# A change to a kernel

A Trainium2 kernel in Tile. Each change is traced through the code before it is run; then its result is given, and at the end why.

## The inputs

From the reference program:

~~~python
D_MODEL = 2048
BATCH = 1
SEQ = 256
DEPTH = 2
CONV_CH = D_MODEL // 2
CONV_WIDTH = 31
NSA_HEADS = 16
NSA_HEAD_DIM = 64
NSA_KV_GROUPS = 4
NSA_HPG = NSA_HEADS // NSA_KV_GROUPS
NSA_Q = NSA_HEADS * NSA_HEAD_DIM
NSA_KV = NSA_KV_GROUPS * NSA_HEAD_DIM
CMP_STRIDE = 16
CMP_BLOCK = 2 * CMP_STRIDE
CMP_HIDDEN = 256
SLC_BLOCK = 64
SLC_TOPK = 16
WINDOW = 512
Q_BLOCK = 128
FORCE_SCORE = 1.0e3
MIX_WIDTH = CONV_CH + NSA_Q
EVEN_SPLITS = (2 * CONV_CH, NSA_Q, NSA_KV, NSA_KV, NSA_KV, NSA_KV, NSA_KV, NSA_KV, 3 * NSA_HEADS)
EVEN_IN = 2 * CONV_CH + NSA_Q + 6 * NSA_KV + 3 * NSA_HEADS
HG_HEADS = 16
HG_DK = 128
HG_DV = D_MODEL // HG_HEADS
HG_CHUNK = 64
ODD_SPLITS = (HG_HEADS * HG_DK, HG_HEADS * HG_DK, HG_HEADS * HG_DV, HG_HEADS * HG_DV)
ODD_IN = 2 * HG_HEADS * HG_DK + 2 * HG_HEADS * HG_DV
FFN_HIDDEN = ((8 * D_MODEL // 3 + 255) // 256) * 256
N_EVEN = (DEPTH + 1) // 2
N_ODD = DEPTH // 2
EPS = 1e-6
TINY = 1e-30
_drawn_inputs = setup_inputs
def setup_inputs(seed: int = 0) -> dict:
    key = jax.random.key(seed)
    ks = jax.random.split(key, 20)
    dh = NSA_HEAD_DIM
    def nrm(k, shape, scale):
        return jax.random.normal(k, shape, jnp.float32) * scale
    return {
        "x": nrm(ks[0], (BATCH, SEQ, D_MODEL), 1.0),
        "norm_w": 1.0 + nrm(ks[1], (DEPTH, 2, D_MODEL), 0.02),
        "final_norm_w": 1.0 + nrm(ks[2], (D_MODEL,), 0.02),
        "ev_w_in": nrm(ks[3], (N_EVEN, D_MODEL, EVEN_IN), D_MODEL ** -0.5),
        "ev_conv_w": nrm(ks[4], (N_EVEN, CONV_WIDTH, 1, CONV_CH), CONV_WIDTH ** -0.5),
        "ev_conv_b": nrm(ks[5], (N_EVEN, CONV_CH), 0.02),
        "ev_conv_ln_w": 1.0 + nrm(ks[6], (N_EVEN, CONV_CH), 0.02),
        "ev_conv_ln_b": nrm(ks[7], (N_EVEN, CONV_CH), 0.02),
        "ev_cmp_pos": nrm(ks[8], (N_EVEN, 2, CMP_BLOCK, dh), 0.1),
        "ev_cmp_w1": nrm(ks[9], (N_EVEN, 2, CMP_BLOCK * dh, CMP_HIDDEN), (CMP_BLOCK * dh) ** -0.5),
        "ev_cmp_b1": nrm(ks[10], (N_EVEN, 2, CMP_HIDDEN), 0.02),
        "ev_cmp_w2": nrm(ks[11], (N_EVEN, 2, CMP_HIDDEN, dh), CMP_HIDDEN ** -0.5),
        "ev_cmp_b2": nrm(ks[12], (N_EVEN, 2, dh), 0.02),
        "ev_w_out": nrm(ks[13], (N_EVEN, MIX_WIDTH, D_MODEL), MIX_WIDTH ** -0.5),
        "od_w_in": nrm(ks[14], (N_ODD, D_MODEL, ODD_IN), D_MODEL ** -0.5),
        "od_lb_gamma": nrm(ks[15], (DEPTH, HG_HEADS * HG_DK), 0.5),
        "od_gnorm_w": 1.0 + nrm(ks[16], (N_ODD, HG_HEADS * HG_DV), 0.02),
        "od_w_out": nrm(ks[17], (N_ODD, HG_HEADS * HG_DV, D_MODEL), (HG_HEADS * HG_DV) ** -0.5),
        "ffn_w_gu": nrm(ks[18], (DEPTH, D_MODEL, 2 * FFN_HIDDEN), D_MODEL ** -0.5),
        "ffn_w_down": nrm(ks[19], (DEPTH, FFN_HIDDEN, D_MODEL), FFN_HIDDEN ** -0.5),
    }
def setup_inputs(seed=0):
    import zlib
    import numpy as np
    out = dict(_drawn_inputs(seed))
    spreads = {}
    factors = {'final_norm_w': 2.765,
     'ev_conv_ln_w': 3.846,
     'ev_conv_ln_b': 4.551,
     'ev_cmp_b1': 8.0,
     'ev_cmp_b2': 5.024,
     'od_gnorm_w': 6.31}
    for name, (base, spread) in spreads.items():
        noise = np.random.default_rng([zlib.crc32(name.encode()), seed]).standard_normal(out[name].shape)
        drawn = base * np.exp(spread * noise) if base else spread * noise
        out[name] = __import__('jax').numpy.asarray(drawn.astype(out[name].dtype))
    for name, factor in factors.items():
        out[name] = (out[name] * factor).astype(out[name].dtype)
    return out
~~~

## The kernel

This version passes the check below. Parts that the changes do not touch are left out, as marked.

~~~python
from contextlib import ExitStack
import numpy as np
import concourse.bacc as bacc
import concourse.bass as bass
import concourse.tile as tile
from concourse import mybir
from concourse.bass_utils import run_bass_kernel_spmd
F32 = mybir.dt.float32
F32R = mybir.dt.float32r
I32 = mybir.dt.int32
U8 = mybir.dt.uint8
AF = mybir.ActivationFunctionType
ALU = mybir.AluOpType
AX = mybir.AxisListType
S = 256
# ... lines 16 to 32 left out
    ("gamma", 32),
    ("b2k", 1),
    ("pos", 32),
    ("convw", 248),
    ("b2v", 64),
    ("qscale", 8),
    ("slope", 16),
    ("w2k", 256),
    ("w2v", 128),
    ("T0", 128),
    ("T1", 256),
    ("Tc", 32),
    ("cmask", 32),
    ("hmask", 400),
)
def _offsets(cols):
    out, at = {}, 0
    for name, n in cols:
        out[name] = (at, n)
        at += n
    return out, at
OFF_A, NA = _offsets(COLS_A)
OFF_B, NB = _offsets(COLS_B)
class Net:
    def __init__(self, ctx, tc, a):
        self.ctx, self.tc, self.nc, self.a = ctx, tc, tc.nc, a
        pool = lambda name, bufs=1, **kw: ctx.enter_context(tc.tile_pool(name=name, bufs=bufs, **kw))
        self.fix = pool("fix")
# ... lines 61 to 72 stand in the diff
        return f"{base}_{self.n}"
    def tile(self, pool, shape, tag, dtype=F32, bufs=None):
        return pool.tile(shape, dtype, tag=tag, name=self.nm(tag), bufs=bufs)
    def t256(self, tag, bufs=None):
        return self.tile(self.tp, [128, S], tag, bufs=bufs)
    def mx(self):
        return self.tile(self.ps_mx, [128, 512], "mx")
    def ca(self, name):
        o, n = OFF_A[name]
        return self.cst_a[:, o : o + n]
    def cb(self, name):
        o, n = OFF_B[name]
        return self.cst_b[:, o : o + n]
    def rest(self):
        pass
    def in_order(self):
        self.traced = len(self.nc.cur_bb.bb.instructions)
        self.newest = None
    def keep(self):
        new = self.nc.cur_bb.bb.instructions[self.traced :]
        self.traced += len(new)
        for ins in new:
            if ins.engine != mybir.EngineType.PE:
                continue
            if self.newest is not None:
                info = mybir.DependencyInfo(mybir.DependencyClass.NoSync, mybir.DependencyReason.DATA)
                self.tc.add_manual_dep(ins, self.newest, info, reason="in order")
            self.newest = ins.name
    def quarter(self, tag, shape=(128, 4, 2, S), dtype=F32R):
        return self.tile(self.act, list(shape), tag, dtype, bufs=1)
# ... lines 103 to 107 left out
            nc.vector.tensor_sub(lo, src, hi.bitcast(F32))
        else:
            nc.scalar.activation(hi, src, AF.Copy, scale=scale)
            nc.vector.scalar_tensor_tensor(lo, src, scale, hi.bitcast(F32), op0=ALU.mult, op1=ALU.subtract)
    def rsqrt(self, y, v, tag):
        nc = self.nc
        shape = list(v.shape)
        nc.vector.tensor_scalar(y.bitcast(I32), v.bitcast(I32), -0.5, 1597463007.0, op0=ALU.mult, op1=ALU.add)
        for _ in range(3):
            q = self.tile(self.tp, shape, tag + "q", bufs=2)
            nc.vector.tensor_mul(q, y, y)
            nc.vector.scalar_tensor_tensor(q, q, -0.5, v, op0=ALU.mult, op1=ALU.mult)
            nc.vector.scalar_tensor_tensor(y, q, 1.5, y, op0=ALU.add, op1=ALU.mult)
    def inv_rms(self, sums, n):
        nc = self.nc
        v = self.tile(self.tp, [128, 2], "rs_v", bufs=2)
        nc.vector.tensor_scalar(v, sums, 1.0 / n, EPS, op0=ALU.mult, op1=ALU.add)
        tok = self.tile(self.tp, [128, 2], "rs_tok", bufs=2)
        self.rsqrt(tok, v, "rs")
        diag = self.t256("rs_diag", bufs=1)
        for tb in range(2):
            nc.vector.tensor_scalar(
                diag[:, tb * 128 : tb * 128 + 128], self.ca("ident"), tok[:, tb : tb + 1], None, op0=ALU.mult
            )
        pb = self.mx()
        nc.tensor.matmul(pb[:, :S], self.ones, diag, start=True, stop=True)
        bc = self.t256("rs_bc", bufs=2)
        nc.scalar.copy(bc, pb[:, :S])
# ... lines 136 to 152 stand in the diff
                    hi = self.tile(self.wp, [128, 1024], "whi", F32R)
                    lo = self.tile(self.wp, [128, 1024], "wlo", F32R)
                m = nu * ncols
                rs = raw[:, u * ncols : u * ncols + m]
                self.lo_count += 1
                eng = nc.gpsimd if self.lo_pool[self.lo_count % len(self.lo_pool)] else nc.vector
                with self.tc.high_priority(offset=300):
                    nc.scalar.activation(hi[:, :m], rs, AF.Copy)
                    eng.tensor_sub(lo[:, :m], rs, hi[:, :m].bitcast(F32))
                hv = hi[:, :m].rearrange("p (k n) -> p k n", k=nu)
                lv = lo[:, :m].rearrange("p (k n) -> p k n", k=nu)
                yield k + u, nu, hv, lv
                u += nu
            k += nr
    def w_job(self, w, nkt, src, evac, joint=False, ncols=256):
        nc = self.nc
        widths = [min(128, ncols - c) for c in range(0, ncols, 128)]
        ps = [self.tile(self.ps_acc, [128, 512], "acc") for _ in widths]
        for k0, nu, hi, lo in self.units(w, nkt, ncols):
            last = k0 + nu == nkt
            for nt, m in enumerate(widths):
                c = slice(nt * 128, nt * 128 + m)
                o = ps[nt][:m]
                for i in range(nu):
                    k = k0 + i
                    a = src(k)
                    both = a.rearrange("p h t -> p (h t)")
                    h, l = hi[:, i, c], lo[:, i, c]
                    first, end = k == 0, k == nkt - 1
                    if joint:
                        nc.tensor.matmul(o[:, :S], h, a[:, 0, :], start=first, stop=False)
                        nc.tensor.matmul(o[:, :S], h, a[:, 1, :], start=False, stop=False)
                        nc.tensor.matmul(o[:, :S], l, a[:, 0, :], start=False, stop=end)
                    elif end:
                        nc.tensor.matmul(o[:, S:], l, a[:, 0, :], start=False, stop=False)
                        nc.tensor.matmul(o, h, both, start=first, stop=True)
                    else:
                        nc.tensor.matmul(o, h, both, start=first, stop=False)
                        nc.tensor.matmul(o[:, S:], l, a[:, 0, :], start=False, stop=False)
                if last:
                    with self.tc.high_priority(offset=600):
                        evac(nt, ps[nt])
                if joint and nt + 1 < len(widths):
                    yield
            yield
    def x_job(self, w, nkt, ncols, src, evac):
        nc = self.nc
        ps = [self.tile(self.ps_acc, [128, 512], "acc") for _ in range(2)]
        for k0, nu, hi, lo in self.units(w, nkt, ncols):
            last = k0 + nu == nkt
            for tb in range(2):
                t = slice(tb * 128, tb * 128 + 128)
                for i in range(nu):
                    k = k0 + i
                    o = ps[tb][:, :ncols]
                    nc.tensor.matmul(o, src(k)[:, 0, t], hi[:, i, :], start=(k == 0), stop=False)
                    nc.tensor.matmul(o, src(k)[:, 0, t], lo[:, i, :], start=False, stop=False)
                    nc.tensor.matmul(o, src(k)[:, 1, t], hi[:, i, :], start=False, stop=(k == nkt - 1))
                if last:
                    with self.tc.high_priority(offset=600):
                        evac(tb, ps[tb])
            yield
    def half_job(self, w, nkt, ncols, src, evac, keep):
        nc = self.nc
        have = []
        for tb in range(2):
            o = self.tile(self.ps_acc, [128, 512], "acc")[:, :ncols]
            t = slice(tb * 128, tb * 128 + 128)
            for k0, nu, hi, lo in have if tb else self.units(w, nkt, ncols, keep):
                if tb == 0:
                    have.append((k0, nu, hi, lo))
                for i in range(nu):
# ... lines 225 to 227 left out
                    nc.tensor.matmul(o, src(k)[:, 1, t], hi[:, i, :], start=False, stop=(k == nkt - 1))
                if k0 + nu == nkt:
                    with self.tc.high_priority(offset=600):
                        evac(tb, o)
                yield
    def drive(self, jobs, background=(), until=1.0):
        total = sum(n for n, _ in jobs) * until
        bg, done, i = list(background), 0, 0
        for _, g in jobs:
            for _ in g:
                i += 1
                upto = min(len(bg), int(len(bg) * i / total + 1e-6))
                while done < upto:
                    bg[done]()
                    done += 1
                if self.traced is not None:
                    self.keep()
        while done < len(bg):
            bg[done]()
            done += 1
    def total(self, ps):
        nc = self.nc
        c = self.t256("e_c")
        nc.scalar.copy(c, ps[:, S:])
        s = self.t256("e_s")
        nc.vector.tensor_add(s, ps[:, :S], c)
        return s
    def scaled(self, ps, tag="e_u", bufs=None):
        s = self.total(ps)
        u = self.t256(tag, bufs)
# ... lines 258 to 269 left out
    def turn_norm(self, c, w, xhl):
        nc = self.nc
        for f2 in range(4 * c, 4 * c + 4, 2):
            pt = self.mx()
            for i in range(4):
                f, tb = f2 + i // 2, i % 2
                x = self.x[:, tb, f * 128 : f * 128 + 128]
                nc.tensor.transpose(pt[:, i * 128 : i * 128 + 128], x, self.ca("ident"))
            for i in range(2):
                f = f2 + i
                self.split(xhl(f), pt[:, i * 256 : i * 256 + 256], w[:, f : f + 1])
# ... lines 281 to 302 left out
    def ffn(self, wgu, wdn, xhl, final, keep=None):
        nc = self.nc
        chunk = 0
        for s, (h0, nh) in enumerate(SLABS):
            mhl = self.quarters("mhl")
            jobs = []
            for p in range(nh // 2):
                gates = [None, None]
                def evac_a(nt, ps, gates=gates):
                    u = self.scaled(ps)
                    g = self.t256("f_g", bufs=4)
                    nc.scalar.activation(g, u, AF.Silu)
                    gates[nt] = g
                def evac_b(nt, ps, gates=gates, p=p):
                    u = self.scaled(ps)
                    h = self.t256("f_h", bufs=2)
                    nc.vector.tensor_mul(h, gates[nt], u)
                    self.split(mhl(2 * p + nt), h)
                jobs.append((4, self.w_job(wgu[chunk], KD, xhl, evac_a)))
                jobs.append((4, self.w_job(wgu[chunk + 1], KD, xhl, evac_b)))
                chunk += 2
            if s == 0:
                self.drive(jobs[:1], [self.norm_done], until=0.25)
                jobs = jobs[1:]
            self.drive(jobs)
            last = s == len(SLABS) - 1
            jobs = []
            for c in range(4):
# ... lines 331 to 334 left out
                if last and c == 3 and keep is not None:
                    jobs.append((nh, self.half_job(wdn[s][c], nh, 512, mhl, evac_d, keep)))
                else:
                    jobs.append((nh // 2, self.x_job(wdn[s][c], nh, 512, mhl, evac_d)))
            self.drive(jobs)
    def even(self, xhl, start, sums):
# ... lines 341 to 345 left out
        cin = self.tile(cv, [128, 8, PAD + S], "cin")
        cy = self.tile(cv, [128, 8, S], "cy")
# ... lines 348 to 351 left out
        def scaled(ps):
            u = self.t256("e_u")
            nc.vector.tensor_mul(u, ps[:, :S], self.bc)
            return u
        def job(c, evac, n=8):
            return (n, self.w_job(wi[c], KD, xhl, evac, joint=True))
        def evac_g(i):
            def f(nt, ps):
                g = self.t256("f_g", bufs=4)
                nc.scalar.activation(g, scaled(ps), AF.Sigmoid)
                nc.gpsimd.tensor_mul(g, g, self.bc)
                gates[2 * i + nt] = g
            return f
        def evac_a(i):
            def f(nt, ps):
                j = 2 * i + nt
                nc.vector.tensor_mul(cin[:, j, PAD:], ps[:, :S], gates[j])
            return f
        def conv_steps(i):
            st = {}
            def tap(b, t):
# ... lines 373 to 376 left out
                x, y = cin[:, j, t : t + S], st["y"][:, b]
# ... lines 378 to 383 left out
        def conv_job(i):
            return [job(2 * i, evac_g(i)), job(2 * i + 1, evac_a(i))]
        conv = [st for i in range(4) for st in conv_steps(i)]
        def ln_steps():
            st = {}
            w, b = self.cb("lnw"), self.cb("lnb")
            four = lambda t: t.unsqueeze(1).to_broadcast([128, 4, S])
            def mean(j0, j1):
                if j0 == 0:
                    st["m"] = self.mx()[:, :S]
                    six = self.t256("e_s")
# ... lines 395 to 401 left out
            def center(h):
                y = cy[:, 4 * h : 4 * h + 4]
                nc.vector.tensor_sub(y, y, four(st["m"]))
                q = st[h] = self.quarter(f"mhl{h}", (128, 4, S), F32)
                nc.scalar.activation(q, y, AF.Square)
                nc.vector.tensor_add(q[:, 0:2], q[:, 0:2], q[:, 2:4])
            def var():
                v = self.mx()[:, :S]
                for j in range(4):
                    nc.tensor.matmul(v, self.mean1024, st[j // 2][:, j % 2], start=(j == 0), stop=(j == 3))
                st["v"] = self.t256("rs_diag", bufs=1)
                nc.vector.tensor_scalar(st["v"], v, EPS, None, op0=ALU.add)
                st["r"] = self.t256("rs_bc", bufs=2)
            def root():
                self.rsqrt(st["r"], st["v"], "ln")
            def out(h):
                y = cy[:, 4 * h : 4 * h + 4]
                nc.vector.tensor_mul(y, y, four(st["r"]))
                for j in range(4 * h, 4 * h + 4):
                    nc.scalar.activation(cy[:, j], cy[:, j], AF.Silu, scale=w[:, j : j + 1], bias=b[:, j : j + 1])
# ... lines 422 to 428 left out
            rest = [self.rest]
            return [lambda: mean(0, 6)], (
                [lambda: mean(6, 8)] + two(center) + rest * 2 + [var, root] + two(out) + rest + two(parts)
            )
        kt = [self.tile(ep, [128, 2, 2, S], f"kt{P}", F32R) for P in range(2)]
        vt = [self.tile(ep, [128, 512], f"vt{tb}") for tb in range(2)]
        gt = self.tile(ep, [128, 2, 48], "gt")
        kc = [self.tile(ep, [128, 2, S], f"kc{kv}") for kv in range(2)]
# ... lines 437 to 440 left out
        def evac_k(br):
            def f(nt, ps):
                parts(kt[nt][:, 0, br], kt[nt][:, 1, br], scaled(ps))
# ... lines 444 to 446 left out
        def evac_gate(nt, ps):
            u = self.t256("e_u")
            nc.vector.tensor_mul(u[:48], ps[:48, :S], self.bc[:48])
            g = self.t256("f_g", bufs=4)
            nc.scalar.activation(g[:48], u[:48], AF.Sigmoid)
            self.gate_rows = g
        def turn_gates():
            pt = self.mx()
            for tb in range(2):
                nc.tensor.transpose(
                    pt[:, tb * 48 : tb * 48 + 48], self.gate_rows[:48, tb * 128 : tb * 128 + 128], self.ca("ident")[:48, :48]
                )
            nc.vector.tensor_copy(gt.rearrange("p b n -> p (b n)"), pt[:, :96])
        def evac_q(P, i):
            def f(nt, ps):
                j = 2 * i + nt
                if j == 0:
                    qs.append(self.quarter(f"mhl{2 + P}"))
                u = scaled(ps)
                sc = self.cb("qscale")[:, P * 4 + j : P * 4 + j + 1]
                self.split(qs[P][:, j], u, sc)
            return f
        def evac_c(kv):
            def f(nt, ps):
                nc.vector.tensor_mul(kc[kv][:, nt, :], ps[:, :S], self.bc)
            return f
        self.vbd = self.tile(ep, [128, 4, 4, 64], "vbd")
# ... lines 474 to 487 stand in the diff
        self.lo_pool = (0, 1, 1, 1)
        self.drive(
            conv_job(1)
            + conv_job(2)
            + conv_job(3)
            + [job(8, evac_k(0)), job(9, evac_k(1))]
            + [(8, self.x_job(a["ev_v"], KD, 512, xhl, evac_v))]
            + [(1, self.w_job(a["ev_gate"], KD, xhl, evac_gate, joint=True, ncols=48))]
            + [job(12 + i, evac_q(0, i)) for i in range(2)],
            conv[:-20] + ln_first + conv[-20:],
            until=0.98,
        )
        self.lo_pool = (0,)
        self.in_order()
        self.drive(
            [job(14 + i, evac_q(1, i)) for i in range(2)] + [job(10, evac_c(0)), job(11, evac_c(1))],
            ln_rest + [turn_gates],
            until=0.8,
        )
        cv_ctx.close()
        ns = self.ns = ns_ctx.enter_context(self.tc.tile_pool(name="ns", bufs=2))
        sums = []
        def both(P):
            def get():
                if not sums:
                    sums.append(self.quarter("xhl2", (128, 8, S), F32))
                return sums[0][:, 4 * P : 4 * P + 4]
# ... lines 515 to 531 left out
        for i in range(11):
            for late, k in ((3, "values"), (2, "turn0"), (2, "turn1"), (1, "weigh"), (0, "scores0"), (0, "scores1")):
                if 0 <= i - late < 8:
                    P, j = divmod(i - late, 4)
                    heads.append(lambda f=attn[P][0][k], j=j: f(j))
            if i < 3:
                heads += [self.rest] * 2
        first, other = heads[:40] + [self.rest], self.compress_steps(kc) + attn[0][1] + [self.rest] * 2
        def spread(x, y):
            at = [((i + 0.5) / len(z), f) for z in (x, y) for i, f in enumerate(z)]
            return [f for _, f in sorted(at, key=lambda t: t[0])]
        self.drive(out_jobs(0, 8), spread(first, other) + [self.rest] * 2)
        self.drive(out_jobs(8, 12), spread(heads[40:], attn[1][1][:-1]) + [self.rest] + attn[1][1][-1:], until=0.9)
# ... lines 545 to 548 left out
        self.drive(out_jobs(12, 16, xhl2))
# ... lines 550 to 552 left out
    def compress_steps(self, kc):
        nc, a = self.nc, self.a
        st = {}
        def gather(kv):
            t = kc[kv]
            mem = self.quarter(f"xhl{kv}", (128, 2 * S + KD * 60), F32)
            st["u", kv] = u = mem[:, 0 : 2 * S].rearrange("p (a t) -> p a t", a=2)
            st["f", kv] = mem[:, 2 * S :].rearrange("p (j g n) -> p j g n", j=KD, g=2)
            nc.scalar.dma_start(u[0:64], t[64:128])
            nc.scalar.dma_start(u[64:128], t[0:64])
        def blocks(kv, par):
            f, r = st["f", kv], slice(par * 64, par * 64 + 64)
            pos = self.cb("pos")[:, kv * 16 : kv * 16 + 16]
            for gp in range(2):
                src = kc[kv] if par == gp else st["u", kv]
                for nt in range(2):
                    v = src[r, nt, :].rearrange("p (n j two) -> p j n two", j=8, two=2)[:, :, :, par]
                    for jh in range(2):
                        j = slice(jh * 8, jh * 8 + 8)
                        nc.gpsimd.tensor_add(
                            f[r, j, gp, nt * 15 : nt * 15 + 15],
# ... lines 574 to 576 left out
        def first(r):
            raw = self.tile(self.wp, [128, 2048], "raw")
            rv = raw.rearrange("p (a k n) -> p a k n", a=2, k=4)
            for kv in range(2):
                nc.sync.dma_start(rv[:, kv], a["cmp_w1"][kv, :, r * 4 : r * 4 + 4, :])
# ... lines 582 to 585 left out
            for i in range(4):
                j = r * 4 + i
                for kv in range(2):
                    nc.tensor.matmul(
                        st["ps"][kv * 64 : kv * 64 + 60, 0:256],
                        st["f", kv][:, j].rearrange("p g n -> p (g n)"),
                        rv[:, kv, i],
# ... lines 593 to 595 left out
        def take():
            nc.scalar.copy(st["h"][0:60], st["ps"][0:60, 0:256])
            nc.vector.tensor_copy(st["h"][64:124], st["ps"][64:124, 0:256])
        def bias():
            st["z"] = self.tile(self.ep, [128, 2, 2, 60], "cz")
            pt = self.mx()
            for half in range(2):
                c = slice(half * 128, half * 128 + 128)
                nc.tensor.transpose(pt[:, c], st["h"][:, c], self.ca("ident"))
            for kv in range(2):
                for half in range(2):
                    b = self.cb("b1")[:, kv * 2 + half : kv * 2 + half + 1]
                    c = half * 128 + kv * 64
                    nc.vector.tensor_scalar(st["z"][:, kv, half], pt[:, c : c + 60], b, None, op0=ALU.add)
        def hidden():
# ... lines 611 to 614 left out
        def keys():
            w2 = self.cb("w2k").rearrange("p (h n) -> p h n", h=2)
            b2 = self.cb("b2k")
            ps = self.mx()
            for half in range(2):
                nc.tensor.matmul(ps[:, :60], w2[:, half, :], st["z"][:, 0, half], start=(half == 0), stop=(half == 1))
            kf = self.tile(self.ep, [128, 2, 16], "kcf")
            nc.vector.memset(kf, 0.0)
            for gp in range(2):
                r = slice(gp * 64, gp * 64 + 64)
                nc.vector.tensor_scalar(
                    kf[r, :, 0:15],
                    ps[r, gp * 30 : gp * 30 + 30].rearrange("p (a n) -> p a n", a=2),
                    b2[r],
                    None,
                    op0=ALU.add,
                )
            hi, lo = self.kcmp[:, 0, :, 96:112], self.kcmp[:, 1, :, 96:112]
            nc.scalar.activation(hi, kf, AF.Copy)
            nc.vector.tensor_sub(lo, kf, hi.bitcast(F32))
        def spread():
            st["rep"] = rep = self.quarter("xhl0", (128, 2, 4, 4, 32), F32)
            nc.gpsimd.memset(rep, 0.0)
            for half in range(2):
                for g in range(4):
                    c = (g % 2) * 30 + (g // 2) * 15
                    nc.gpsimd.tensor_copy(
                        rep[:, half, g, :, 0:15],
                        st["z"][:, 1, half, c : c + 15].unsqueeze(1).to_broadcast([128, 4, 15]),
                    )
        def values():
            w2 = self.cb("w2v").rearrange("p (h n) -> p h n", h=2)
            ps = self.mx()
            for g in range(4):
                for half in range(2):
                    nc.tensor.matmul(
                        ps[:, g * 64 : g * 64 + 64],
                        st["rep"][:, half, g].rearrange("p h n -> p (h n)"),
                        w2[:, half, :],
                        start=(half == 0),
                        stop=(half == 1),
                    )
            b2 = self.cb("b2v")
            for h in range(4):
                r = slice(h * 32, h * 32 + 32)
                nc.vector.tensor_add(
                    self.vbd[r, :, h, :],
                    ps[r, 0:256].rearrange("p (g d) -> p g d", g=4),
                    b2[r].unsqueeze(1).to_broadcast([32, 4, 64]),
                )
        out = [lambda: gather(0), lambda: gather(1)]
# ... lines 666 to 672 stand in the diff
        ident = self.ca("ident")
        tok = [slice(0, 128), slice(128, 256)]
        rows = [slice(0, 64), slice(64, 128)]
        st = {}
        def scores(tb, j):
            if tb == 0:
                z = [self.tile(self.ns, [128, 768], "a_z", bufs=4) for _ in range(2)]
                sm = self.tile(self.ns, [128, 2, 2, 2], "a_s", bufs=3)
                nm = self.tile(self.ns, [128, 8], "a_n", bufs=3)
                st[j] = [z, sm, [], nm]
            if True:
                z, sm, _, nm = st[j]
                n = 128 * (tb + 1)
                ps = [self.mx(), self.mx()]
                for i, (qi, ki) in enumerate(((0, 0), (0, 1), (1, 0))):
                    for half, r in enumerate(rows):
                        nc.tensor.matmul(
                            ps[half][:, : 2 * n].rearrange("p (b n) -> p b n", b=2),
                            q4[r, j, qi, tok[tb]],
                            kt[r, ki, :, 0:n],
                            start=(i == 0),
                            stop=(i == 2),
                        )
                for half in range(2):
                    for br in range(2):
                        c = tb * 256 + br * n
                        i = (half * 2 + tb) * 2 + br
# ... lines 700 to 709 left out
                    for br in range(2):
# ... lines 711 to 713 left out
                        nc.scalar.activation(
                            zz, zz, AF.Exp, scale=-1.0, bias=nm[:, i : i + 1], accum_out=sm[:, half, tb, br : br + 1]
                        )
        def weigh(j):
            z, sm = st[j][:2]
            smf = sm.rearrange("p a t b -> p (a t b)")
            nc.vector.tensor_scalar(smf, smf, TINY, None, op0=ALU.max)
            nc.vector.reciprocal(smf, smf)
            g = gt.rearrange("p t (b q a j) -> p q j a t b", b=3, q=2, a=2)[:, P, j]
            for half in range(2):
                nc.vector.tensor_mul(sm[:, half], sm[:, half], g[:, half, :, 1:3])
            for half in range(2):
                for tb in range(2):
                    n = 128 * (tb + 1)
                    for br in range(2):
                        c = tb * 256 + br * n
                        zz = z[half][:, c : c + n]
                        w = sm[:, half, tb, br : br + 1]
                        if half == 0:
                            nc.vector.tensor_scalar(zz, zz, w, None, op0=ALU.mult)
                        else:
                            nc.scalar.activation(zz, zz, AF.Copy, scale=w)
        def turn(half, j):
            if True:
                z = st[j][0][half]
                p1, p2 = self.mx(), self.mx()
                for br in range(2):
                    c = br * 256
                    nc.tensor.transpose(p1[:, c : c + 128], z[:, br * 128 : br * 128 + 128], ident)
# ... lines 743 to 750 stand in the diff
            pts = st.pop(j)[2]
            for i, (br, sb) in enumerate(((0, 0), (1, 0), (0, 1), (1, 1))):
                for half, r in enumerate(rows):
                    c = br * 256 + (2 * P + half) * 64
                    v = vt[sb][:, c : c + 64]
                    if sb:
                        nc.tensor.matmul(
                            po[r, 128:256], v, pts[half][:, 512 + br * 128 : 640 + br * 128], start=False, stop=(i == 3)
                        )
                    else:
# ... lines 761 to 767 stand in the diff
            steps[f"scores{i}"] = lambda j, i=i: scores(i, j)
        cs = {}
        def cmp_scores():
            mem = self.quarter(f"xhl{3 - 2 * P}", (128, 1280), F32)
            z = cs["z"] = mem[:, 0:256].rearrange("p (b h n) -> p b h n", b=2, h=8)
            cs["p"] = mem[:, 256:768].rearrange("p (h n) -> p h n", h=16)
            cs["t"] = mem[:, 768:1280]
            raw = [cs["t"][:, 0:256], cs["t"][:, 256:512]]
            ps = [self.mx(), self.mx()]
            for j in range(4):
                for i, (ki, qi) in enumerate(((0, 0), (0, 1), (1, 0))):
                    for half, r in enumerate(rows):
                        nc.tensor.matmul(
                            ps[half][:, :S],
                            self.kcmp[r, ki, P, 96 - 32 * j : 224 - 32 * j],
                            q4[r, j, qi],
                            start=(j == 0 and i == 0),
                            stop=(j == 3 and i == 2),
                        )
            for half in range(2):
                nc.scalar.copy(raw[half], ps[half][:, :S])
        def cmp_own():
            z = cs["z"]
            raw = [cs["t"][:, 0:256], cs["t"][:, 256:512]]
            pt = self.mx()
            for tb in range(2):
                for half in range(2):
                    c = (tb * 2 + half) * 128
                    nc.tensor.transpose(pt[:, c : c + 128], raw[half][:, tok[tb]], ident)
            tc_ = self.cb("Tc").rearrange("p (b n) -> p b n", b=2).unsqueeze(2).to_broadcast([128, 2, 8, 16])
            pv = pt.rearrange("p (b h n) -> p b h n", b=2, h=8)[:, :, :, 0:16]
# ... lines 799 to 825 left out
        def cmp_turn():
            pp = cs["p"]
            pt = self.mx()
            for half in range(2):
                for tb in range(2):
                    i, k = half * 2 + tb, tb * 8 + half * 4
                    nc.tensor.transpose(
                        pt[:, i * 128 : i * 128 + 128], pp[:, k : k + 4].rearrange("p h n -> p (h n)"), ident
                    )
            nc.scalar.copy(cs["t"], pt)
        def cmp_values(m):
            po = self.mx()
            for jj in range(2):
                for half, r in enumerate(rows):
                    nc.tensor.matmul(
                        po[r, jj * 256 : jj * 256 + 256],
# ... lines 842 to 846 left out
            for jj in range(2):
                j = 2 * m + jj
                u = self.t256("e_u")
                nc.vector.tensor_add(u, po[:, jj * 256 : jj * 256 + 256], o()[:, j])
                self.split(self.mhl(8 + 4 * P + j), u)
        rest = self.rest
        third = [cmp_scores, rest, cmp_own, cmp_exp, cmp_sum, rest, rest, cmp_turn, rest]
# ... lines 854 to 872 left out
    def odd(self, xhl):
# ... lines 874 to 880 left out
        for n in (64,) + (64, 32, 16) * len(LEVELS):
            m = hmask[:, 4 * o : 4 * o + 4 * n].rearrange("p (r t) -> p r t", r=4)
            nc.gpsimd.tensor_copy(m, self.cb("hmask")[:, o : o + n].unsqueeze(1).to_broadcast([128, 4, n]))
            masks.append(m)
            o += n
        G = [dict() for _ in range(4)]
        def evac_f(g, i):
            def f(nt, ps):
                hh = 2 * i + nt
# ... lines 890 to 892 left out
                c = slice(hh * S, hh * S + S)
                h = 4 * g + hh
                u = self.scaled(ps)
                s = self.t256("f_g", bufs=4)
# ... lines 897 to 903 left out
        def evac_q(g, i):
            def f(nt, ps):
                hh = 2 * i + nt
# ... lines 907 to 923 left out
        def jobs(g, what):
            out = []
            for w in what:
                if w in "fq":
                    ev = evac_f if w == "f" else evac_q
                    base = (0 if w == "f" else 8) + 2 * g
                    out += [(4, self.w_job(a["od_fq"][base + i], KD, xhl, ev(g, i))) for i in range(2)]
                else:
                    fn = AF.Copy if w == "i" else AF.Silu
                    base = (0 if w == "i" else 4) + g
                    out.append((8, self.x_job(a["od_ig"][base], KD, 512, xhl, evac_x(g, w, fn))))
            return out
        def tree(g):
# ... lines 937 to 953 left out
            def products(n):
# ... lines 955 to 959 left out
                st["ps"] = banks = [self.mx() for _ in range(0, 8, ni)]
# ... lines 961 to 969 left out
            def take(n, j0, j1):
# ... lines 971 to 1002 left out
            def halves():
                Q, K, A = st["Q"], st["K"], st["A"]
                nc.scalar.copy(A[0:64, :, 0:64], A[0:64, :, 64:128])
# ... lines 1006 to 1011 left out
                nc.scalar.copy(A[0:64, :, 64:128], pv[0:64])
# ... lines 1013 to 1017 left out
            def cross():
                Q, K = st["Q"], st["K"]
                ps = self.mx()
                for h in range(4):
                    nc.tensor.matmul(
                        ps[:, h * 128 : h * 128 + 128].rearrange("p (k n) -> p k n", k=2),
                        K[:, h * S : h * S + 128],
# ... lines 1025 to 1029 left out
                nc.scalar.copy(X, ps)
            out = []
            for n in range(len(LEVELS)):
                out += [lambda n=n: prepare(n), self.rest, lambda n=n: (products(n), rise(n))]
                m = 1 if n else 2
                out += [lambda n=n, j=j, m=m: take(n, j, j + m) for j in (0, m)]
            return out + [halves, cross, self.rest]
        def output(g):
            st = G[g]
            def mix():
                A, X, iv = st["A"], st["X"], st["i"]
                banks = [self.mx() for _ in range(2)]
# ... lines 1042 to 1057 left out
                        axis=AX.X,
                    )
                nc.vector.tensor_scalar(ss, ss, 1.0 / 128, EPS, op0=ALU.mult, op1=ALU.add)
                st["r"] = r = self.tile(op, [128, 8], "rr")
                self.rsqrt(r, ss, "or")
            def gate(tb):
                o, r, gv = st["o"], st["r"], st["g"]
                ov = o[:, tb].rearrange("p (h d) -> p h d", h=4)
                nc.gpsimd.tensor_mul(o[:, tb], o[:, tb], gv[tb])
                nc.vector.tensor_mul(ov, ov, r[:, tb * 4 : tb * 4 + 4].unsqueeze(2).to_broadcast([128, 4, 128]))
            def turn():
                banks = [self.mx() for _ in range(2)]
                for hp, pt in enumerate(banks):
                    for ii in range(2):
                        for tb in range(2):
                            c = ii * 256 + tb * 128
                            k = (hp * 2 + ii) * 128
                            nc.tensor.transpose(pt[:, c : c + 128], st["o"][:, tb, k : k + 128], ident)
                for hp, pt in enumerate(banks):
                    for ii in range(2):
                        h = 4 * g + 2 * hp + ii
                        self.split(mhl(h), pt[:, ii * 256 : ii * 256 + 256], self.cb("gnorm")[:, h : h + 1])
            return [mix, self.rest], [lambda: gate(0), lambda: gate(1), self.rest, turn]
        O = [output(g) for g in range(4)]
        js = jobs(0, "fqig")
        self.drive(js[:1], [self.norm_done], until=0.25)
        self.drive(js[1:])
        self.in_order()
# ... lines 1086 to 1093 stand in the diff
            def f(tb, ps):
                self.add_residual(c, tb, ps)
                then(c, tb)
            return f
        wo = a["od_out"]
        js = [(8, self.x_job(wo[c], KD, 512, mhl, evac_res(c))) for c in range(4)]
        self.drive(js[:1], O[3][1], until=0.5)
        self.traced = None
        self.drive(js[1:])
        op_ctx.close()
        return xhl2
    def run(self):
        nc, a = self.nc, self.a
        self.cst_a = self.tile(self.fix, [128, NA], "cst_a")
        self.cst_b = self.tile(self.fix, [128, NB], "cst_b")
        for name in ("nw", "ident"):
            o, n = OFF_A[name]
            load = nc.sync if name == "nw" else nc.scalar
            load.dma_start(self.cst_a[:, o : o + n], a["cst_a"][:, o : o + n])
        self.x = self.tile(self.fix, [128, 2, D], "x")
        self.ones = self.tile(self.fix, [128, 128], "ones")
        nc.vector.memset(self.ones, 1.0)
        self.mean1024 = self.tile(self.fix, [128, 128], "mean1024")
# ... lines 1117 to 1123 stand in the diff
        def first_norm(i):
            if i % 2 == 0:
                xw.append(self.quarter(f"mhl{i // 2}", (128, 2, 4, S), F32))
            x = xw[i // 2][:, 0, i % 2 * 2 : i % 2 * 2 + 2]
            nc.sync.dma_start(x, a["x"][:, 2 * i : 2 * i + 2, :])
            for j in range(2):
                f = 2 * i + j
                self.split(xhl(f), x[:, j], self.nw(0)[:, f : f + 1])
        def first_squares(h):
            if h == 0:
                self.tc.keep_in_program_order(nc.sync.dma_start(self.x, a["xt"]))
                self.ss = self.tile(self.tp, [128, 2, 2], "n_ss1", bufs=1)
            for tb in range(2):
                junk = xw[2 * h + tb][:, 1].rearrange("p a b -> p (a b)")
                x = self.x[:, tb, h * 1024 : h * 1024 + 1024]
                out = self.ss[:, tb, h : h + 1]
                if tb == 0:
                    nc.scalar.activation(junk, x, AF.Square, accum_out=out)
                else:
                    nc.vector.tensor_tensor_reduce(
                        out=junk, in0=x, in1=x, scale=1.0, scalar=0.0, op0=ALU.mult, op1=ALU.add, accum_out=out
                    )
# ... lines 1146 to 1152 stand in the diff
        self.ffn(a["gu0"], a["dn0"], xhl, self.to_norm(self.nw(2), nxt))
        xhl = self.odd(nxt)
        fw = self.ctx.enter_context(self.tc.tile_pool(name="fw", bufs=1))
        fnw = self.tile(fw, [128, D], "fnw")
        nc.sync.dma_start(fnw, a["fnw"])
        part = [None, None]
        def last(c, tb):
            self.square(c, tb)
            cols = [slice(i * 512, i * 512 + 512) for i in range(4)]
            x = [self.x[:, tb, i] for i in cols]
            if c < 3:
                nc.gpsimd.tensor_mul(x[c], x[c], fnw[:, cols[c]])
                if c == 2:
                    p = part[tb] = self.tile(self.tp, [128, 1], "l_p", bufs=2)
                    nc.vector.tensor_reduce(out=p, in_=self.ss[:, tb, 0:3], op=ALU.add, axis=AX.X)
                    nc.vector.tensor_scalar(p, p, EPS * D, None, op0=ALU.add)
                return
            h = self.tile(self.tp, [128, 1], "l_v", bufs=2)
            nc.vector.tensor_scalar(h, self.ss[:, tb, 3:4], part[tb], -0.5 / D, op0=ALU.add, op1=ALU.mult)
            r = self.tile(self.tp, [128, 1], "l_r", bufs=2)
            nc.vector.tensor_scalar(r.bitcast(I32), h.bitcast(I32), -0.5, 519526879.0, op0=ALU.mult, op1=ALU.add)
            q = self.tile(self.tp, [128, 1], "l_q", bufs=2)
            for _ in range(3):
                nc.vector.scalar_tensor_tensor(q, r, h, r, op0=ALU.mult, op1=ALU.mult)
                nc.vector.scalar_tensor_tensor(r, q, 1.5, r, op0=ALU.add, op1=ALU.mult)
            for i in (0, 1, 2, 3):
                if i == 3:
                    nc.vector.scalar_tensor_tensor(x[i], x[i], r, fnw[:, cols[i]], op0=ALU.mult, op1=ALU.mult)
# ... lines 1181 to 1186 left out
def _chunks(w, ncols):
    k, n = w.shape
    return np.ascontiguousarray(w.reshape(k // 128, 128, n // ncols, ncols).transpose(2, 1, 0, 3))
# ... lines 1190 to 1220 left out
def kernel(**inputs):
# ... lines 1222 to 1224 left out
    arr = {"x": np.ascontiguousarray(i["x"][0].T.reshape(KD, 128, S).transpose(1, 0, 2))}
# ... lines 1226 to 1236 left out
    parts.append(q[:, order].reshape(D, 1024))
# ... lines 1238 to 1249 left out
    for l in range(2):
        w = i["ffn_w_gu"][l].reshape(D, 2, HID // 256, 256).transpose(0, 2, 1, 3).reshape(D, 2 * HID)
        arr[f"gu{l}"] = _chunks(w, 256)
        for s, (h0, nh) in enumerate(SLABS):
            arr[f"dn{l}_{s}"] = _chunks(i["ffn_w_down"][l][h0 * 128 : (h0 + nh) * 128], 512)
# ... lines 1255 to 1268 left out
    arr["cst_a"] = np.ascontiguousarray(np.concatenate([c[n] for n, _ in COLS_A], 1), f)
    arr["cst_b"] = np.ascontiguousarray(np.concatenate([c[n] for n, _ in COLS_B], 1), f)
    nc = bacc.Bacc("TRN2", target_bir_lowering=False, num_devices=1)
    a = {n: nc.dram_tensor(f"in_{n}", v.shape, mybir.dt.from_np(v.dtype), kind="ExternalInput").ap() for n, v in arr.items()}
    for l in range(2):
        a[f"dn{l}"] = [a[f"dn{l}_{s}"] for s in range(len(SLABS))]
# ... lines 1275 to 1280 left out
    return np.ascontiguousarray(out.transpose(1, 0, 2).reshape(1, S, D))
~~~

## The check

Each version is built for the chip and then run in the instruction-level simulator with its race detector on. The run must end, and the outputs must be finite and agree with the reference within bounds. A version can fail by a data race, a semaphore race, a deadlock, NaN or inf, wrong values, a read of memory that it has not written, or a refusal by the build. The simulator fills memory that was never written with NaN and refuses most reads of bytes that still belong to an earlier tile. Tile gives a tile its slot at its first write; tiles of one tag take their slots in the order in which the code first writes them, while other ready work may be reordered; a deadlock over slots is found when the kernel is built.

## Change 1, to the kernel above

~~~diff
--- before.py
+++ after.py
@@ -61,12 +61,12 @@
         self.act = pool("act")
         self.wp = pool("wp", 3)
         self.tp = pool("tp", 3)
-        self.ps_acc = pool("ps_acc", 4, space=bass.MemoryType.PSUM)
-        self.ps_mx = pool("ps_mx", 4, space=bass.MemoryType.PSUM)
+        self.ps_acc = pool("ps_acc", 3, space=bass.MemoryType.PSUM)
+        self.ps_mx = pool("ps_mx", 5, space=bass.MemoryType.PSUM)
         self.n = 0
         self.lo_count, self.lo_pool = 0, (0,)
         self.raw_size = 2048
-        self.raw_first = [2, 2]
+        self.fine = True
         self.traced = None
     def nm(self, base):
         self.n += 1
@@ -136,17 +136,21 @@
         return tok, bc
     def units(self, w, nkt, ncols, keep=None):
         nc = self.nc
+        fine, self.fine = self.fine, False
         per_raw = max(1, self.raw_size // ncols)
-        per = max(1, 1024 // ncols)
+        per = max(1, (512 if fine else 1024) // ncols)
         k = 0
         while k < nkt:
-            nr = min(self.raw_first.pop(0) if self.raw_first else per_raw, nkt - k)
+            nr = min(per_raw, nkt - k)
             raw = self.tile(self.wp, [128, 2048], "raw")
             rv = raw[:, : nr * ncols].rearrange("p (k n) -> p k n", k=nr)
-            nc.sync.dma_start(rv, w[:, k : k + nr, :])
+            if not fine:
+                nc.sync.dma_start(rv, w[:, k : k + nr, :])
             u = 0
             while u < nr:
                 nu = min(per, nr - u)
+                if fine:
+                    nc.sync.dma_start(rv[:, u : u + nu], w[:, k + u : k + u + nu, :])
                 if keep is not None and (k + u) // per < 4:
                     hi, lo = (self.tile(keep, [128, 1024], f"{x}{(k + u) // per}", F32R) for x in ("khi", "klo"))
                 else:
@@ -474,14 +478,16 @@
         nc.gpsimd.memset(self.vbd, 0.0)
         self.kcmp = self.tile(ep, [128, 2, 2, 224], "kcmp", F32R)
         nc.gpsimd.memset(self.kcmp.bitcast(F32), 0.0)
-        self.raw_size = 1024
         held = []
+        def hold(nt, ps):
+            c = self.t256("f_h", bufs=2)
+            nc.scalar.copy(c, ps[:, :S])
+            held.append((nt, c))
         def first_gates():
             with self.tc.high_priority(offset=600):
-                for nt, ps in held:
-                    evac_g(0)(nt, ps)
-        self.drive([job(0, lambda nt, ps: held.append((nt, ps)), 10)], start, until=0.8)
-        self.raw_size = 2048
+                for nt, c in held:
+                    evac_g(0)(nt, c)
+        self.drive([job(0, hold, 16)], start, until=0.875)
         ln_first, ln_rest = ln_steps()
         sums = sums[:2] + [self.rest, lambda: self.tc.keep_in_program_order(nc.sync.dma_start(self.cst_b, a["cst_b"]))] + sums[2:]
         self.drive([job(1, evac_a(0))], [self.rest] + sums + [first_gates], until=0.75)
@@ -666,7 +672,7 @@
         out += [lambda kv=kv, par=par: blocks(kv, par) for kv in range(2) for par in range(2)]
         out += [lambda r=r: first(r) for r in range(4)]
         rest = [self.rest]
-        out += [take] + rest + [bias, hidden] + rest + [lambda: (keys(), spread())] + rest * 2
+        out += [take] + rest + [bias, hidden] + rest * 2 + [lambda: (keys(), spread())] + rest * 2
         return out + [values]
     def nsa(self, P, q4, kt, vt, gt, o):
         nc = self.nc
@@ -743,8 +749,9 @@
                     nc.tensor.transpose(p1[:, c + 128 : c + 256], z[:, 256 + c : 384 + c], ident)
                     nc.tensor.transpose(p2[:, br * 128 : br * 128 + 128], z[:, 384 + c : 512 + c], ident)
                 pt = self.tile(self.ns, [128, 768], "a_t", bufs=3)
-                nc.scalar.copy(pt[:, 0:512], p1)
-                nc.vector.tensor_copy(pt[:, 512:768], p2[:, 0:256])
+                with self.tc.high_priority(offset=300):
+                    nc.scalar.copy(pt[:, 0:512], p1)
+                    nc.vector.tensor_copy(pt[:, 512:768], p2[:, 0:256])
                 st[j][2].append(pt)
         def values(j):
             po = self.mx()
@@ -761,7 +768,8 @@
                         nc.tensor.matmul(
                             po[r, 0:256], v, pts[half][:, br * 256 : br * 256 + 256], start=(i == 0), stop=False
                         )
-            nc.scalar.copy(o()[:, j], po[:, 0:256])
+            with self.tc.high_priority(offset=300):
+                nc.scalar.copy(o()[:, j], po[:, 0:256])
         steps = {"values": values, "weigh": weigh}
         for i in range(2):
             steps[f"turn{i}"] = lambda j, i=i: turn(i, j)
@@ -1086,8 +1094,10 @@
         self.drive(jobs(1, "fqig"), tree(0) + O[0][0] + O[0][1])
         self.drive(jobs(2, "fqi"), tree(1) + O[1][0] + O[1][1])
         self.drive(jobs(3, "fqi"), tree(2) + O[2][0])
-        self.drive(jobs(2, "g"), tree(3)[:9])
-        self.drive(jobs(3, "g"), tree(3)[9:] + O[2][1] + O[3][0])
+        t, rest = tree(3), [self.rest]
+        self.drive(jobs(2, "g"), t[:10])
+        late = [t[10], *O[2][1][:2]] + rest + t[12:15] + rest + [t[15]] + rest + O[2][1][3:] + [t[16]] + rest * 2 + O[3][0]
+        self.drive(jobs(3, "g"), late)
         xhl2 = self.new_xhl()
         then = self.to_norm(self.nw(3), xhl2)
         def evac_res(c):
@@ -1117,7 +1127,7 @@
         nc.vector.memset(self.mean1024, 1.0 / 1024)
         nc.scalar.copy(self.tile(self.tp, [128, 1], "l_r", bufs=2), self.ones[:, 0:1])
         warm = self.mx()
-        for _ in range(14):
+        for _ in range(17):
             nc.tensor.matmul(warm[:, 0:128], self.ones, self.ones, start=True, stop=True)
         xhl = self.new_xhl()
         xw = []
@@ -1146,7 +1156,7 @@
         first_norm(0)
         xhl = self.even(
             xhl,
-            [lambda: first_norm(1), self.rest] + [lambda i=i: first_norm(i) for i in range(2, 8)],
+            [f for i in range(1, 8) for f in (self.rest, lambda i=i: first_norm(i))],
             [lambda: first_squares(0), lambda: first_squares(1), self.norm_done],
         )
         nxt = self.new_xhl()
~~~

### Trace

1. The hunks, in order.
   - Pools: `ps_acc` 4→3 and `ps_mx` 4→5. `raw_first` becomes `fine`.
   - `units`: the first call uses 512-wide units and one DMA per unit into slices of `raw`.
   - `even`: `hold` copies acc tiles into `f_h` tiles. `first_gates` reads those copies, the job is declared as 16 trips with `until=0.875`, and `raw_size` stays 2048.
   - `compress_steps`: one extra rest.
   - `turn` and `values`: the evacuation copies get `high_priority(offset=300)`.
   - `odd`: `tree(3)` is built once and its steps are reordered into `late`.
   - `run`: 17 warm matmuls instead of 14, and a `start` list of 14 items.

2. PSUM space. Each tile of either pool is `[128, 512]` fp32, 2 KiB, one bank. 3+5 = 8 banks, and the chip has 8 per partition, as 4+4 used. It fits exactly.

3. Can three acc slots deadlock? `w_job` makes at most 2 acc tiles, `x_job` makes 2, and `half_job` has one at a time. When the next job first writes, the previous job's evac is already traced, so every accessor of the older tile precedes the wait. One free slot plus two released by evacs is enough.
   - The former exception was `held.append((nt, ps))`, which kept two acc tiles alive while job 1 took two more.
   - Now `nc.scalar.copy(c, ps[:, :S])` is the last accessor and depends on matmuls alone. Job 1's second tile waits only for that copy.
   - `st["ps"]` in `first` is created in lines left out. If it is an acc tile, it is one live tile beside an x_job pair, 3 of 3; if an mx tile, that pool grew.

4. `hold` operands. `c` is `[128, 256]` F32 in SBUF, written by ScalarE from PSUM, which is legal.
   - `evac_g(0)(nt, c)` runs `scaled(c)`, whose `ps[:, :S]` takes all 256 columns of `c`. Job 0 is joint, so only columns `:S` of the bank were ever written, and only those are copied.
   - `f_h` has `bufs=2` here and in `ffn`, in the same pool `tp`; two tiles are held, nt 0 and 1. The printed lines show no other `f_h` user before `first_gates`.
   - The tag already existed, so SBUF does not grow from it.

5. Fine units. `units` is a generator, so `fine, self.fine = self.fine, False` runs at its first `next`, which is job 0, the first driven job.
   - `per_raw` = 2048//256 = 8 and `per` = 512//256 = 2. First raw: k=0, nr=8, u = 0, 2, 4, 6. The DMA writes `rv[:, u : u + nu]`, 512 columns at u·256, from `w[:, k+u : k+u+2]`.
   - `rs = raw[:, u * ncols : u * ncols + m]` with m=512 reads exactly that slice, after its DMA in trace order. Last: k=8, u=6 covers k-tiles 14 and 15.
   - Does each byte have a writer before its read? Yes, unit by unit, and Tile supplies the DMA wait. `whi`/`wlo` are written and viewed over `:m` only.

6. Trip count. 16/2 = 8 units, each yielding once between the two nt and once at the end: 16, matching `job(0, hold, 16)`. Later jobs have per=4, 4 units, 8 yields, the default.

7. Is `xhl(k)` traced before its matmul? `total` = 16·0.875 = 14.0 and `start` has 14 items, so after yield i exactly i items are done.
   - Unit 0 needs k 0 and 1 from the earlier `first_norm(0)`. Unit 1 begins after yield 2, with rest and `first_norm(1)` done.
   - Unit j begins after yield 2j, and item 2j is `first_norm(j)`. Unit 7 begins after yield 14, with `first_norm(7)` done.
   - The margin is zero but right at every unit.

8. Job 1: background is rest, 5 items of `sums`, `first_gates`: 7 items over 8·0.75 = 6 yields. By yield 6 all are done; `evac_a` nt 0 is traced after yield 6, in the fourth unit. So `norm_done` (which sets `self.bc`) and the gates precede it. `f_g` has 4 buffers, of which two are held then.

9. Compress rest. The list goes from 19 to 20 and its inner order is kept: `hidden` still precedes `keys`/`spread`, `values` is still last. Could `cmp_values` for P=0 now come before the `o()` rows it adds?
   - In `heads`, P=0's last `values` opens i=6, index 4+5+7+18 = 34, so position 34.5/41 ≈ 0.84.
   - Adding one item ahead moves every later item from (i+.5)/L to (i+1.5)/(L+1), which is later. So the consumer moves away from its producer, never toward it.
   - The exact tail of `attn[0][1]` is left out.

10. Priority hunks. They change scheduler order only. `a_t` is still first written in code order, and Tile still orders p1, p2 and po against their transposes and matmuls. ScalarE and VectorE copying p1 and p2 touch different tiles, hence different banks. No operand changes.

11. `late`. The hmask sizes give 64 + 3·112 = 400, so `LEVELS` has 3 entries. `tree` has 3·5+3 = 18 items: 10 prepare, 11 rest, 12 products/rise, 13 and 14 takes, 15 halves, 16 cross, 17 rest.
   - `t[:10]` runs levels 0 and 1. `late` runs 10, then 12 to 14, 15, 16: nothing but rests 11 and 17 is dropped.
   - `O[2][1]` is gate 0, gate 1, rest, turn; `[:2]` and `[3:]` drop only the rest. Gates read `st["o"]` and `st["r"]` from `O[2][0]`, driven one drive earlier, and `gv` from `jobs(2, "g")`, whose evacs precede this drive.
   - `mix(3)` follows cross and turn(2), so an older `o` or `rr` has had its reads traced.

12. Does turn(2) before cross(3) close a slot cycle? `turn` takes two mx banks and its splits release them at once; cross takes one; products' banks are consumed by the takes directly after. PE is kept in trace order, and none of these releases waits on a later PE instruction. Where Q and K of group 3 are stored is in lines left out, so nothing is concluded there.

13. Warm matmuls: 17 overwrites with `start=True` in one unread mx bank, of initialised `ones`. Harmless.

14. Weighing. No certain fault appears. The riskiest new access is job 0's release of its acc tiles under three slots; `nc.scalar.copy(c, ps[:, :S])` closes it. Next is the zero-margin norm schedule, closed by 14 items over 14.0. Remaining doubt sits in unprinted allocations. The version is expected to pass.

Verdict before the run: it passes the check (chance of passing: 88 in 100).

### Result

The version passed the check.

## Why change 1 passed

A near version read memory that it had not written, or went out of bounds:

~~~text
RuntimeError: Attempt to read data for sbuf tensor xhl0_9_104 (id: 13) accessed memory that's uninitialized
~~~

From that version to this one:

~~~diff
--- before.py
+++ after.py
@@ -488,5 +488,5 @@
                 for nt, c in held:
                     evac_g(0)(nt, c)
-        self.drive([job(0, hold, 16)], start, until=1.0)
+        self.drive([job(0, hold, 16)], start, until=0.875)
         ln_first, ln_rest = ln_steps()
         sums = sums[:2] + [self.rest, lambda: self.tc.keep_in_program_order(nc.sync.dma_start(self.cst_b, a["cst_b"]))] + sums[2:]
~~~

The easiest place to break is the pacing of `start` in job 0. `first_norm(i)` writes `xhl(2i)` and `xhl(2i+1)`. With `fine`, a unit holds two k-tiles, so unit j reads exactly what `first_norm(j)` writes, and the 14-item list makes that call item 2j. Each unit gives two trips.

`drive` runs `int(len(bg) * i / total + 1e-6)` items after trip i. With `until=0.875`, total is 16·0.875 = 14, so i items have run: unit j is traced after trip 2j, with item 2j done. There is no slack.

The near version's `until=1.0` makes total 16. After trip 2 only int(1.75) = 1 item has run, the rest, so unit 1 is traced before `first_norm(1)`. Units 2 to 7 are short too: 1.75j is below 2j.

Tile derives dependencies from accesses in trace order, so a read traced before its write gets no wait on it. The message names `xhl0_9_104` as uninitialized but not the reader. Likely it is unit 1's matmul on `xhl(2)`, since a default `quarter` holds four k-tiles.

On a chip. No chip run of this version is shown, and a pass in the simulator leaves that open.

The trace in hindsight. Step 7 decided it: it worked out total 14.0 and matched item 2j to unit j. Step 14 ranks this second to the release of the accumulator tiles, although the near version's failure lies in the schedule.

Step 11 is false in "driven one drive earlier": `O[2][0]` stands in the `jobs(3, "fqi")` call, and `jobs(2, "g")` lies between, so it is two calls earlier; the order it needed still holds.

Steps 3, 9 and 12 left open where `first` takes its tile, the tail of `attn[0][1]`, and the Q and K storage. The pass settles that no slot deadlock comes of them, which is found when the kernel is built; it settles the order asked in step 9 for the simulator only.

To carry over. When a change resizes the units of a driven job or its `until`, recompute for every unit how many background items have been traced when it starts, and check that the item writing its operand is among them.
